# A change to a kernel

A Trainium2 kernel in raw Bass. Each change is traced through the code before it is run; then its result is given, and at the end why.

## The inputs

From the reference program:

~~~python
D_MODEL = 1024
BATCH = 1
SEQ = 256
DEPTH = 1
HEAD_DIM = 64
MOBA_HEADS = 8
NSA_HEADS = 8
NSA_KV_HEADS = 2
NSA_GROUP = NSA_HEADS // NSA_KV_HEADS
MIX_WIDTH = (MOBA_HEADS + NSA_HEADS) * HEAD_DIM
MOBA_BLOCK = 256
MOBA_TOPK = 3
NSA_CMP_LEN = 32
NSA_CMP_STRIDE = 16
NSA_SLC_BLOCK = 64
NSA_SLC_TOPN = 16
NSA_WINDOW = 512
NSA_BRANCHES = 3
N_EXPERTS = 32
TOP_K = 4
D_FF = D_MODEL
SWIGLU_LIMIT = 7.0
SWIGLU_ALPHA = 1.702
MOE_ROW_BLOCK = 256
Q_BLOCK = 64
RMS_EPS = 1e-5
NEG_BIG = -1e30
NSA_GATE_COLS = NSA_BRANCHES * NSA_HEADS
IN_COLS = 3 * MOBA_HEADS * HEAD_DIM + NSA_HEADS * HEAD_DIM + 2 * NSA_BRANCHES * NSA_KV_HEADS * HEAD_DIM + NSA_GATE_COLS
kernel_name = 'hybrid_moba_nsa_moe_alibi'
_drawn_inputs = setup_inputs
def setup_inputs(seed: int = 0) -> dict:
    key = jax.random.key(seed)
    k = jax.random.split(key, 20)
    hd, L = HEAD_DIM, NSA_CMP_LEN
    def nrm(kk, shape, scale):
        return jax.random.normal(kk, shape, jnp.float32) * scale
    return {
        'x': nrm(k[0], (BATCH, SEQ, D_MODEL), 1.0),
        'attn_norm_g': 1.0 + nrm(k[1], (DEPTH, D_MODEL), 0.02),
        'w_in': nrm(k[2], (DEPTH, D_MODEL, IN_COLS), D_MODEL ** -0.5),
        'cmp_pe_k': nrm(k[3], (DEPTH, L, hd), 0.1),
        'cmp_pe_v': nrm(k[4], (DEPTH, L, hd), 0.1),
        'cmp_w1_k': nrm(k[5], (DEPTH, L * hd, hd), (L * hd) ** -0.5),
        'cmp_w2_k': nrm(k[6], (DEPTH, hd, hd), hd ** -0.5),
        'cmp_w1_v': nrm(k[7], (DEPTH, L * hd, hd), (L * hd) ** -0.5),
        'cmp_w2_v': nrm(k[8], (DEPTH, hd, hd), hd ** -0.5),
        'w_out': nrm(k[9], (DEPTH, MIX_WIDTH, D_MODEL), MIX_WIDTH ** -0.5),
        'ffn_norm_g': 1.0 + nrm(k[10], (DEPTH, D_MODEL), 0.02),
        'w_router': nrm(k[11], (DEPTH, D_MODEL, N_EXPERTS), D_MODEL ** -0.5),
        'b_router': nrm(k[12], (DEPTH, N_EXPERTS), 0.01),
        'w_up': nrm(k[13], (DEPTH, N_EXPERTS, D_MODEL, 2 * D_FF), D_MODEL ** -0.5),
        'b_up': nrm(k[14], (DEPTH, N_EXPERTS, 2 * D_FF), 0.01),
        'w_down': nrm(k[15], (DEPTH, N_EXPERTS, D_FF, D_MODEL), D_FF ** -0.5),
        'b_down': nrm(k[16], (DEPTH, N_EXPERTS, D_MODEL), 0.01),
        'final_norm_g': 1.0 + nrm(k[17], (D_MODEL,), 0.02),
    }
def setup_inputs(seed=0):
    import zlib
    import numpy as np
    out = dict(_drawn_inputs(seed))
    spreads = {}
    factors = {'cmp_pe_k': 3.153, 'b_up': 8.0, 'b_down': 8.0, 'final_norm_g': 2.872}
    for name, (base, spread) in spreads.items():
        noise = np.random.default_rng([zlib.crc32(name.encode()), seed]).standard_normal(out[name].shape)
        drawn = base * np.exp(spread * noise) if base else spread * noise
        out[name] = __import__('jax').numpy.asarray(drawn.astype(out[name].dtype))
    for name, factor in factors.items():
        out[name] = (out[name] * factor).astype(out[name].dtype)
    return out
~~~

## The kernel

This version passes the check below. Parts that the changes do not touch are left out, as marked.

~~~python
from contextlib import ExitStack
import concourse.bass as bass
from concourse import mybir
P = 128
ALU = mybir.AluOpType
ACT = mybir.ActivationFunctionType
AX = mybir.AxisListType
F32 = mybir.dt.float32
I32 = mybir.dt.int32
U32 = mybir.dt.uint32
ds = bass.ds
TOK = 64
# ... lines 13 to 17 left out
def hybrid_layer(nc, x, attn_norm_g, w_in, cmp_pe_k, cmp_pe_v, cmp_w1_k, cmp_w2_k, cmp_w1_v, cmp_w2_v, w_out,
                 ffn_norm_g, w_router, b_router, w_up, b_up, w_down, b_down, final_norm_g, out):
    _, S, D = x.shape
    E = w_router.shape[2]
    F = w_down.shape[2]
    HD = 64
# ... lines 24 to 49 left out
    UP_UNITS = 4
    DOWN_UNITS = 2
    EXPERT_UNITS = UP_UNITS + DOWN_UNITS
# ... lines 53 to 63 left out
    job_at = {n: i for i, n in enumerate(jobs)}
    last_job_of_chunk = {"vn": "vn1", "nq": "nq1", "kk": "kcvc", "mv": "mv1", "mq": "mq1", "mk": "mk3"}
    ctx = ExitStack()
    with ctx:
        def sb(name, shape, dt=F32):
            return ctx.enter_context(nc.sbuf_tensor(name, shape, dt))
        def sem(name):
            return ctx.enter_context(nc.semaphore(name))
        ps = ctx.enter_context(nc.psum_tensor("ps", [P, 8, 512], F32))
# ... lines 73 to 91 left out
        xt = sb("xt", [P, NT, D])
# ... lines 93 to 98 left out
        sq_sum = sb("sq_sum", [P, 6, 4])
        ms = sb("ms", [P, 6])
        root = sb("root", [P, 6])
        rstd = sb("rstd", [P, 6])
        eps = sb("eps", [P, 1])
# ... lines 104 to 107 left out
        at = [0]
        BUP_AT = 2680
        def carve(n, *dims):
            a = work[:, at[0]:at[0] + n]
            at[0] += n
            assert at[0] <= WORK
# ... lines 114 to 136 left out
        at[0] = BUP_AT
        R = [carve(2 * LP * 15, 2, LP, 15) for _ in range(2)]
        hx = carve(64)
        assert at[0] <= BUP_AT + 1024
# ... lines 141 to 148 left out
        attention_end = at[0]
        at[0] = 0
# ... lines 151 to 153 left out
        yv = carve(512)
# ... lines 155 to 160 left out
        WT = work[2 * E:3 * E, at[0] - 144:at[0] + 112]
        top = carve(16, 2, 8)
        top4 = carve(16, 2, 8)
        splits = [None, work[:, at[0]:at[0] + P]]
# ... lines 165 to 171 left out
        assert at[0] == BUP_AT
        bup = carve(1024)
        bd = bup[2 * E:3 * E]
        sel = carve(64)
        eye2 = carve(32)
        pcol = carve(2)
        pm = carve(128, 2, 64)
# ... lines 179 to 184 stand in the diff
        more_k = carve(MORE)
        flag = carve(MORE)
        nflag = carve(1)
        rank = carve(MORE)
        iota_o = carve(NOV)
        split0 = work[:, at[0]:at[0] + P]
# ... lines 191 to 197 left out
        at[0] = max(at[0], attention_end)
        pw = carve(256, 2, 128)
        wr = pw.rearrange("p n t -> p (n t)").rearrange("p (k e) -> p k e", e=E)
        cT = carve(256, 2, 128)
        br = cT[:, 0, 0:E]
        prmT = cT[:, 1, 0:48]
# ... lines 204 to 211 left out
        XG, XTB = 0, 1
# ... lines 213 to 217 left out
        OUT = [[4, 5], [6, 7]]
# ... lines 219 to 224 left out
        last_half_in = {u: sem(f"last_half_in{u}") for u in (3, 5)}
# ... lines 226 to 244 left out
        squared = [sem(f"squared{h}") for h in range(2)]
        rooted = sem("rooted")
        dve_chain = sem("dve_chain")
        ms_ready = sem("ms_ready")
        rstd_ready = sem("rstd_ready")
# ... lines 250 to 315 left out
        a_ready = sem("a_ready")
        aT_done = sem("aT_done")
        aT_read = sem("aT_read")
        down_used = sem("down_used")
        y_read = sem("y_read")
        cT_done = sem("cT_done")
# ... lines 322 to 327 stand in the diff
        x_v = x.rearrange("o (n p) d -> (o n) p d", p=P)
        out_v = out.rearrange("o (n p) d -> (o n) p d", p=P)
        win_v = w_in.rearrange("o (k p) n -> p (o k) n", p=P)
        up_v = w_up.rearrange("o e (u p j) f -> (o e) u p (j f)", p=P, j=4)
        down_v = w_down.rearrange("o e (p j) d -> (o e) p (j d)", p=P)
        def win_unit(c, k):
# ... lines 334 to 361 left out
        def single(g):
            return extra[:, :] if g in EXTRAS else ring[:, slot_of(g), :]
        def same_place(g):
            return [f for f in range(EXPERT_UNITS * E)
# ... lines 366 to 368 left out
        def loaded_by(g):
            return once_in[UNITS] if g in EXTRAS else place_in[slot_of(g)]
        def arrivals(last):
            return sum(2 if UNITS <= g < HALF_END else 1 for g in same_place(last)
                       if UNITS <= g <= last and not EXPERT_UNITS * PAIRED <= g < EXPERT_UNITS * LATE)
        def single_in(g):
            if g < UNITS:
                return once_in[g], 32 if g in (0, 6, 8, UNITS - 1) else 16
            return loaded_by(g), 16 * arrivals(g)
        def pair_at(c, i):
            return (slot_of(EXPERT_UNITS * LOOPED) // 2 + 3 * c + i) % PAIRS
# ... lines 380 to 385 left out
        def _(sp):
            for n in range(NT):
                sp.dma_start(xt[:, n, :], x_v[n]).then_inc(x_in[n], 16)
            def load_win(c, half, lo, n, at):
                k = slice(4 * half, 4 * half + 4)
                place = ring[:, spot(CHUNKS.index(c)), 0:KD * chunk_width[c]].rearrange("p (k n) -> p k n", k=KD)
                sp.dma_start(place[:, k, at:at + n], win_v[:, k, lo:lo + n]).then_inc(win_in[c][half], 16)
            nq = ring[:, spot(CHUNKS.index("nq")), :].rearrange("p (k n) -> p k n", k=KD)
            for q in range(4):
                k = slice(2 * q, 2 * q + 2)
# ... lines 396 to 409 left out
            def load_unit(e, u, place, loaded):
                part = slice(u % 2 * UNIT, u % 2 * UNIT + UNIT)
                if u < UP_UNITS:
                    sp.dma_start(place, up_v[ds(e, 1), u // 2].rearrange("a p f -> p (a f)")[:, part])\
                      .then_inc(loaded, 16)
                else:
                    sp.dma_start(place, down_v[ds(e, 1)].rearrange("a p f -> p (a f)")[:, part])\
                      .then_inc(loaded, 16)
            def half_of(place, half):
                return place[:, half * UNIT // 2:(half + 1) * UNIT // 2]
            def load_half(e, u, half, at, loaded):
                part = slice(u % 2 * UNIT + half * UNIT // 2, u % 2 * UNIT + (half + 1) * UNIT // 2)
                rows = up_v[ds(e, 1), u // 2] if u < UP_UNITS else down_v[ds(e, 1)]
                sp.dma_start(at, rows.rearrange("a p f -> p (a f)")[:, part]).then_inc(loaded, 16)
            def load_pair(e, i, place, loaded):
                if i < 2:
                    sp.dma_start(place, up_v[ds(e, 1), i].rearrange("a p f -> p (a f)")).then_inc(loaded, 16)
                else:
                    sp.dma_start(place, down_v[ds(e, 1)].rearrange("a p f -> p (a f)")).then_inc(loaded, 16)
# ... lines 429 to 436 left out
            for u, c in enumerate(CHUNKS):
                if c == "mv":
                    load_half(1, 2, 0, half_of(single(8), 0), once_in[8])
# ... lines 440 to 444 left out
                if u == 0:
                    load_half(0, 0, 0, half_of(single(0), 0), once_in[0])
                    load_half(1, 5, 1, half_of(single(UNITS + 1), 1), place_in[spot(0)])
                else:
                    load_unit(0, u, single(u), once_in[u])
            def used(g):
                b, u = g // EXPERT_UNITS, g % EXPERT_UNITS
                if u < UP_UNITS:
                    sp.wait_ge(up_used, b * UP_UNITS + u + (b > 0))
                else:
                    sp.wait_ge(down_used, b * DOWN_UNITS + u - UP_UNITS + 1)
            sp.wait_ge(job_done, job_at["om10"] + 1)
            load_half(1, 0, 0, half_of(single(6), 0), once_in[6])
            sp.wait_ge(job_done, job_at["om11"] + 1)
            load_half(1, 0, 1, half_of(single(6), 1), once_in[6])
            sp.wait_ge(pv_done, NSLOT)
            load_unit(1, 1, single(7), once_in[7])
            load_half(1, 2, 1, half_of(single(8), 1), once_in[8])
            load_half(0, 0, 1, aside, once_in[0])
            sp.wait_ge(half_done, 3)
            load_half(1, 3, 0, half_of(single(9), 0), once_in[9])
            sp.wait_ge(half_done, 5)
            load_half(1, 3, 1, half_of(single(9), 1), once_in[9])
# ... lines 468 to 471 left out
            load_half(1, 5, 0, half_of(single(UNITS + 1), 0), place_in[spot(0)])
            sp.wait_ge(first_half_used, 2)
            load_half(2, 0, 0, half_of(single(UNITS + 2), 0), place_in[spot(1)])
            used(1)
            load_half(2, 0, 1, half_of(single(UNITS + 2), 1), place_in[spot(1)])
            def half_used(g):
                b, u = g // EXPERT_UNITS, g % EXPERT_UNITS
                if u < UP_UNITS:
                    sp.wait_ge(first_half_used, b * UP_UNITS + u + 1)
                else:
                    sp.wait_ge(first_down_used, b * DOWN_UNITS + u - UP_UNITS + 1)
            for g in range(UNITS + 3, HALF_END):
                half_used(user_of_place(g))
                load_half(g // EXPERT_UNITS, g % EXPERT_UNITS, 0, half_of(single(g), 0), loaded_by(g))
                used(user_of_place(g))
                load_half(g // EXPERT_UNITS, g % EXPERT_UNITS, 1, half_of(single(g), 1), loaded_by(g))
            for g in range(HALF_END, PAIRED * EXPERT_UNITS):
                used(user_of_place(g))
                load_unit(g // EXPERT_UNITS, g % EXPERT_UNITS, single(g), loaded_by(g))
            def load_pairs(b, c):
                for i in range(3):
                    if i == 0:
                        sp.wait_ge(up_used, b * UP_UNITS + (4 - 2 * UP_UNITS))
                    elif i == 1:
                        sp.wait_ge(down_used, b * DOWN_UNITS + (2 - 2 * DOWN_UNITS))
                    else:
                        sp.wait_ge(up_used, b * UP_UNITS + (2 - UP_UNITS))
                    load_pair(b, i, pair_place(pair_at(c, i)), pair_in[pair_at(c, i)])
            for b in range(PAIRED, LOOPED):
                for i in range(3):
                    used(user_of_place(EXPERT_UNITS * b + 2 * i + 1))
                    load_pair(b, i, pair_place(pair_at(b - LOOPED, i)), pair_in[pair_at(b - LOOPED, i)])
            with sp.Fori(0, (LATE - LOOPED) // CYCLE) as m:
                for r in range(CYCLE):
                    load_pairs(m * CYCLE + (LOOPED + r), r)
            for b in range(LATE - (LATE - LOOPED) % CYCLE, LATE):
                load_pairs(b, (b - LOOPED) % CYCLE)
# ... lines 509 to 515 stand in the diff
                    load_unit(b, u, single(g), loaded_by(g))
            used(EXTRAS[-1])
            sp.dma_start(gfin, final_norm_g.rearrange("(o d) -> o d", o=1).partition_broadcast(P)
                         .rearrange("p o d -> p (o d)")).then_inc(gfin_in, 16)
            sp.wait_ge(ovi_ready, 1)
            more = sp.value_load(ovi[0:1, 2 * NOV:2 * NOV + 1], min_val=0, max_val=NOV)
            with sp.If(more > 0):
                with sp.Fori(0, more) as o:
                    e = sp.value_load(ovi[0:1, ds(o, 1)], min_val=0, max_val=E - 1)
                    sp.wait_ge(down_used, o * DOWN_UNITS + E * DOWN_UNITS)
                    for u in range(EXPERT_UNITS):
                        load_unit(e, u, ring[:, spot(6 + u), :], place_in[spot(6 + u)])
            for half in range(2):
                h = slice(512 * half, 512 * half + 512)
# ... lines 530 to 535 left out
        def _(pool):
# ... lines 537 to 542 left out
            pool.memset(eps[:], EPS).then_inc(ident_ready, 1)
# ... lines 544 to 593 left out
        def _(act):
# ... lines 595 to 600 left out
            act.activation(root[:, 5:6], ident[:, 0:1], ACT.Sqrt)
            def square(n):
                act.wait_ge(x_in[n], 16)
                act.activation(xs[:, n, :], xt[:, n, :], ACT.Square, accum_out=sq_sum[:, n, 0:1]).then_inc(squared[0], 1)
            def take_root(j):
                act.wait_ge(ms_ready, j - 1)
                act.activation(root[:, j:j + 1], ms[:, j:j + 1], ACT.Sqrt, scale=1.0 / D, bias=eps[:]).then_inc(rooted, 1)
# ... lines 608 to 610 left out
            for k in range(4, 8):
                t = act.activation(xT[:, k, 0:P], ps[:, XB[1], (k - 4) * P:(k - 3) * P], ACT.Copy, scale=gaT[:, k:k + 1])
            t.then_inc(xT_ready[1], 1)
            square(1)
            act.wait_ge(squared[0], 2)
            act.activation(root[:, 0:2], sq_sum[:, 0:2, 0], ACT.Sqrt, scale=1.0 / D, bias=eps[:]).then_inc(rooted, 2)
            def read_job(name):
# ... lines 618 to 622 left out
                if kind in ("mq", "nq"):
                    t = act.activation((mqT if kind == "mq" else nqT)[:, 2 * n:2 * n + 2, :], pair, ACT.Copy,
                                       scale=-HD ** -0.5)
                elif name == "mk0":
                    t = act.activation(mkT[:, 0:2, :], pair, ACT.Copy)
                elif kind == "mk":
                    t = act.activation(mkT[:, n, :], b[:, 0:S], ACT.Copy)
                elif kind == "mv":
                    t = act.activation(mv[:, n, :], b, ACT.Copy)
                elif kind == "ks":
                    t = act.activation(kT, pair, ACT.Copy)
                elif kind == "vn":
                    act.activation(vn[:, n, :], b[:, 0:256], ACT.Copy)
                    t = act.activation(gtmp[:, n, :], b[:, 256:280], ACT.Exp, scale=-1.0)
                elif kind == "cm":
                    act.wait_ge(const_ready, 7)
                    for g in range(G):
                        k = slice(g * HD, (g + 1) * HD)
                        act.activation(kcT[k, 16 * g:16 * g + NC], b[k, 0:NC], ACT.Copy)
                    for g in range(G):
                        for r in range(2):
                            k = slice(64 * g + 32 * r, 64 * g + 32 * r + 32)
                            t = act.activation(vc[k, r, g * HD:(g + 1) * HD], b[k, HD + g * HD:HD + (g + 1) * HD],
                                               ACT.Copy)
                elif kind == "ct":
                    t = act.activation(pcT, pair, ACT.Copy)
# ... lines 649 to 653 left out
            def exp_z(s, m):
                q = (s % 2) * 2 + m
                act.wait_ge(z_done, 2 * s + m + 1)
                act.activation(z[:, q, 0:P], z[:, q, 0:P], ACT.Exp, bias=zmin[:, q, 0:1], scale=-1.0,
                               accum_out=zsum[:, q, 0:1])
                act.activation(z[:, q, P:3 * P], z[:, q, P:3 * P], ACT.Exp, bias=zmin[:, q, 1:2], scale=-1.0,
                               accum_out=zsum[:, q, 1:2]).then_inc(exp_done, 1)
            def read_pT(s, m):
# ... lines 662 to 664 left out
                act.activation(pT[:, m, :], ps[:, TB[m], 0:3 * P], ACT.Copy).then_inc(pT_read, 1)
            for s in range(NSLOT + 1):
                if s == NSA_SLOTS + 1:
                    act.wait_ge(cpv_done, 1)
                    act.activation(oT[:, 2:4, :], ps[:, OB[1], :].rearrange("p (k q) -> p k q", k=2), ACT.Copy)\
# ... lines 670 to 675 left out
                if s == NSLOT - 1:
                    act.wait_ge(pv_done, NSLOT - 2)
                    act.activation(oT[:, 4:6, :], ps[:, OB[0], :].rearrange("p (k q) -> p k q", k=2), ACT.Copy)\
                       .then_inc(moba01_read, 1)
                for name in jobs_of_slot.get(s, []):
# ... lines 681 to 686 left out
                    if name == "cm1":
                        act.wait_ge(gelu_t, 1)
                        act.activation(hsq[:, 0:30], ht[:, 0:30], ACT.Exp, scale=-2.0 * 0.7978845608028654)\
                           .then_inc(gelu_exp, 1)
                    if name == "cs":
                        act.wait_ge(cz_ready, 1)
                        act.activation(cz_h[:, :, :, 0:NC], cz_h[:, :, :, 0:NC], ACT.Exp, scale=-1.0)\
                           .then_inc(cexp_done, 1)
            act.wait_ge(pv_done, NSLOT)
            act.activation(oT[:, 7, :], ps[:, SB[1], 0:S], ACT.Copy).then_inc(moba3_read, 1)
            act.activation(root[:, 5:6], ident[:, 0:1], ACT.Sqrt)
            for a in range(4):
                act.activation(eye2[a * E:a * E + E, :], ident[a * E:a * E + E, a * E:a * E + E], ACT.Copy)\
                   .then_inc(eye2_ready, 1)
            act.wait_ge(eye2_ready, 4)
            act.activation(sel[0:2 * E], eye2[0:2 * E, 0:1].broadcast_to([2 * E, TOK]), ACT.Copy).then_inc(sel_ready, 1)
            def square_part(j, part, n, lo, hi):
                if j == 3:
                    act.wait_ge(squared[0], 3 + part)
                act.activation(dump[part][:, 0:hi - lo], xt[:, n, lo:hi], ACT.Square, accum_out=sq_sum[:, j, part:part + 1])\
                   .then_inc(squared[0], 1)
            def read_x2T(n, k0, k1, bank, turned):
                act.wait_ge(xT_ps, turned)
                act.activation(x2T[:, k0:k1, n * P:(n + 1) * P],
                               ps[:, bank, 0:(k1 - k0) * P].rearrange("p (k q) -> p k q", q=P), ACT.Copy)\
# ... lines 712 to 718 left out
            take_root(2)
# ... lines 720 to 727 left out
            act.activation(splits[1], ps[:, COLUMNS[1], P:2 * P], ACT.Copy).then_inc(columns_read[1], 1)
            take_root(3)
            act.wait_ge(td_ready, 1)
            act.activation(texp, tdiff, ACT.Exp).then_inc(te_ready, 1)
            def read_xg(b):
                act.wait_ge(xg_done, b + 1)
                act.activation(xg.rearrange("q (j p) -> q j p", j=4),
                               ps[:, XG, :].rearrange("q (p j) -> q j p", j=4), ACT.Copy)\
                   .then_inc(xg_read, 1)
# ... lines 737 to 743 stand in the diff
                act.activation(cT, ps[:, XG, 0:256].rearrange("p (n q) -> p n q", n=2), ACT.Copy).then_inc(cT_read, 1)
                act.wait_ge(aT_done, b + 1)
# ... lines 746 to 753 stand in the diff
                   .then_inc(sel_ready, 1)
            act.wait_ge(xg_done, 1)
            for i in range(2):
                act.activation(xg.rearrange("q (j p) -> q j p", j=4)[:, i::2],
                               ps[:, XG, :].rearrange("q (p j) -> q j p", j=4)[:, i::2], ACT.Copy)\
                   .then_inc((first_copied, xg_read)[i], 1)
            act.activation(root[:, 5:6], ident[:, 0:1], ACT.Silu)
# ... lines 761 to 763 left out
            read_rest(0, False)
            def run(i):
# ... lines 766 to 768 left out
                read_rest(i, True)
            with act.Fori(1, TAIL) as i:
                run(i)
            act.wait_ge(wT_done, 1)
            act.activation(WT, ps[2 * E:3 * E, XTB, 128:384], ACT.Copy).then_inc(wT_read, 1)
            with act.Fori(TAIL, E - 1) as i:
                run(i)
            act.wait_ge(last_swi, 1)
            act.activation(t2[:, :, 0:64], t1[:, :, 0:64], ACT.Silu, scale=ALPHA).then_inc(last_sig, 1)
# ... lines 778 to 784 stand in the diff
                with act.Fori(0, more) as o:
                    e = act.value_load(ovi[0:1, ds(o, 1)], min_val=0, max_val=E - 1)
                    select(o + E, e)
                    read_xg(o + E)
                    silu(o + E)
                    read_rest(o + E, True)
# ... lines 791 to 809 stand in the diff
                act.wait_ge(scaled_by_g, half + 1)
                act.activation(xs[:, 0, h], xs[:, 0, h], ACT.Copy, scale=rstd[:, 4:5]).then_inc(fin_act, 1)
        @block.tensor
        def _(pe):
            def warm(n):
                for _ in range(n):
# ... lines 816 to 819 left out
            def transposes(src, n, ks, bank):
                for i, k in enumerate(ks):
# ... lines 822 to 851 left out
            def job(name):
# ... lines 853 to 859 left out
                elif kind in ("mq", "mk"):
# ... lines 861 to 863 left out
                elif kind == "mv":
                    t = along(b, "mv", int(name[2]), 0, 512)
                elif name == "nq0":
                    for k in range(KD):
# ... lines 868 to 874 left out
                        for a in range(2):
                            for g in range(G):
                                t = pe.matmul(b[g * HD:(g + 1) * HD, a * S:(a + 1) * S],
                                              win_unit("nq", k)[:, g * S + a * HD:g * S + (a + 1) * HD], xT[:, k, :],
                                              start=(k == 0 and a == 0), stop=(k == KD - 1), skip_group_check=True)
                elif name == "nq1":
                    for a in range(2):
                        o = (2 + a) * HD
                        for k in range(KD):
                            x_k = normed(k)
                            for g in range(G):
                                t = pe.matmul(b[g * HD:(g + 1) * HD, a * S:(a + 1) * S],
                                              win_unit("nq", k)[:, g * S + o:g * S + o + HD], x_k,
                                              start=(k == 0), stop=(k == KD - 1), skip_group_check=True)
                elif kind == "kc":
                    for a in range(2):
                        t = across(b[:, a * S:(a + 1) * S], "kk", lambda w: w[:, a * P:(a + 1) * P])
                elif kind == "ks":
                    for a in range(2):
                        t = across(b[:, a * S:(a + 1) * S], "kk", lambda w: w[:, (2 + a) * P:(3 + a) * P])
                elif kind == "vn":
                    t = along(b[:, 0:280], "vn", int(name[2]), 0, 280)
                elif name == "cm1":
                    pe.wait_ge(cmpw_in, 64)
                    pe.wait_ge(r_ready, 4)
                    for c in range(LP):
                        for i, w in enumerate((w1k, w1v)):
                            t = pe.matmul(b[i * HD:(i + 1) * HD, 0:30], w[:, c, :], R[i][:, :, c, :],
                                          start=(c == 0), stop=(c == LP - 1), skip_group_check=True)
                elif name == "cm2":
# ... lines 905 to 911 left out
                elif kind == "cs":
# ... lines 913 to 917 left out
                elif kind == "ct":
# ... lines 919 to 923 left out
                elif kind == "om":
# ... lines 925 to 961 left out
            def values(s):
# ... lines 963 to 966 left out
                first = slots[s] in (("slc", 0), ("slc", 2), ("moba", 0), ("moba", 2), ("moba", 3))
                for m in range(2):
                    pe.matmul(out_of(s, m), head_of(s, m)[2](0), pT[:, m, 0:S], start=first, stop=True,
                              skip_group_check=True)
                for m in range(2):
                    t = pe.matmul(out_of(s, m)[:, P:S], head_of(s, m)[2](1), pT[:, m, S:S + P], start=False, stop=True,
                                  skip_group_check=True)
                t.then_inc(pv_done, 1)
            def compressed_values():
                wait_job_read(pe, "ct")
                for j in range(HG):
                    t = pe.matmul(ps[:, OB[j // 2], (j % 2) * S:(j % 2) * S + S], vc[:, j % 2, :], pcT[:, j // 2, :],
                                  start=False, stop=True, skip_group_check=True)
# ... lines 980 to 998 left out
            def columns(n, ks, ready, end):
                pe.wait_ge(x2T_ready, ready)
                for k in ks:
                    g = k % 4 * E
                    t = pe.matmul(ps[g:g + E, COLUMNS[n], P:2 * P], wr[:, k, :], x2T[:, k, n * P:(n + 1) * P],
                                  start=(k < 4), stop=(k + 4 >= end), skip_group_check=True)
                return t
            def route(n, ks, ready):
                pe.wait_ge(x2T_ready, ready)
                for k in ks:
                    pe.matmul(ps[:, LOGITS[n], 0:E], x2T[:, k, n * P:(n + 1) * P], wr[:, k, :],
                              start=(k == ks[0]), stop=False, skip_group_check=True)
            def fold(n, start):
                pe.wait_ge(columns_read[n], 1)
                pe.wait_ge(eye2_ready, 4)
                pe.matmul(ps[:, LOGITS[n], 0:E], splits[n], eye2[:, :], start=start, stop=True, skip_group_check=True)\
                  .then_inc(logits_done, 1)
            def keep_warm(n):
                for _ in range(n):
                    pe.matmul(ps[:, OUT[0][0], 0:P], ident[:, :], ones[:], start=True, stop=True)
            def gather_tile(n):
                for h in range(2):
                    t = pe.matmul(ps[h * 64:(h + 1) * 64, XG, :], pm[:, n, :], xt[:, n, h * 512:(h + 1) * 512],
                                  start=(n == 0), stop=(n == 1), skip_group_check=True)
                return t
            def gather(b, first=False):
                pe.wait_ge(pm_ready, b + 1)
                if not first:
                    pe.wait_ge(y_read, b - 1)
# ... lines 1028 to 1030 left out
            def gather_turn(b):
                pe.wait_ge(xg_read, b + 1)
                for j in range(4):
                    t = pe.transpose(ps[:, XTB, j * P:(j + 1) * P], xg[:, j * P:(j + 1) * P], ident[:, :])
                t.then_inc(xgT_done, 1)
            def up_bias(b, prev):
                pe.wait_ge(sel_ready, b + 1)
                if prev:
                    pe.wait_ge(aT_read, b * 2)
                for a in range(2):
                    for h in range(2):
                        t = pe.matmul(UP[h * 64:h * 64 + 64, a, :], sel[a * E:a * E + E],
                                      bup[a * E:a * E + E, :].rearrange("e (p h x) -> e p h x", h=2, x=8)[:, :, h, :],
                                      start=True, stop=False, skip_group_check=True)
                t.then_inc(bias_used, 1)
            def up_first(unit):
                for i, k in enumerate((0, 2, 3, 4, 5, 6, 7, 1)):
                    if i < 3:
                        pe.wait_ge(first_xgT, i + 1)
                    elif k == 5:
                        pe.wait_ge(xgT_read, 1)
                    row = aside if k == 1 else unit(k // 2)[:, k % 2 * 2 * F:(k % 2 + 1) * 2 * F]
                    row = row.rearrange("k (p h x) -> k p h x", h=2, x=8)
                    for a in range(2):
                        for h in range(2):
                            t = pe.matmul(UP[h * 64:h * 64 + 64, a, :], xgT[:, k, :], row[:, a * 64:(a + 1) * 64, h, :],
                                          start=False, stop=(k == 1), skip_group_check=True)
                    t.then_inc(first_half_used if k % 2 == 0 else up_used, 1)
            def up(b, prev, unit, last=False, halves=False):
                up_bias(b, prev)
                pe.wait_ge(xgT_read, b + 1)
                for u in range(UP_UNITS):
                    w = unit(u)
                    for j in range(2):
                        k = 2 * u + j
                        if last and k == KD - 1:
                            pe.wait_ge(last_half_in[u], 16)
                        row = w[:, j * 2 * F:(j + 1) * 2 * F].rearrange("k (p h x) -> k p h x", h=2, x=8)
                        for a in range(2):
                            for h in range(2):
                                t = pe.matmul(UP[h * 64:h * 64 + 64, a, :], xgT[:, k, :],
                                              row[:, a * 64:(a + 1) * 64, h, :],
                                              start=False, stop=(k == KD - 1), skip_group_check=True)
                            if last and k == KD - 1 and a == 0:
                                t.then_inc(half_up, 1)
                        if halves and j == 0:
                            t.then_inc(first_half_used, 1)
                    t.then_inc(up_used, 1)
            def combine_turn(b, ahead):
                pe.wait_ge(pw_ready, b + 1)
                pe.wait_ge(xg_read, b + 1 + ahead)
                for n in range(NT):
                    t = pe.transpose(ps[:, XG, n * P:(n + 1) * P], pw[:, n, :], ident[:, :])
                t.then_inc(cT_done, 1)
            def act_turn(b):
                pe.wait_ge(a_ready, b + 1)
                for j in range(4):
# ... lines 1088 to 1101 stand in the diff
                                          w[:, j * D + h * 512:j * D + (h + 1) * 512],
                                          start=(u == 0 and j == 0), stop=(u == DOWN_UNITS - 1 and j == 3),
                                          skip_group_check=True)
# ... lines 1105 to 1119 stand in the diff
                    pe.wait_ge(pair_in[i], pair_loaded(m, c, u // 2))
                    return ring[:, 2 * i + u % 2, :]
                return unit
            def in_singles(b):
                def unit(u):
                    pe.wait_ge(*single_in(EXPERT_UNITS * b + u))
                    return single(EXPERT_UNITS * b + u)
                return unit
            def run(b, unit, table_read=None, halves=False):
                up(b, True, unit, halves=halves)
                gather(b + 1)
                combine(b - 1)
# ... lines 1132 to 1136 left out
                down(b, unit, halves=halves)
            table = ps[:, XTB, :]
# ... lines 1139 to 1160 left out
            def down_bias():
                pe.wait_ge(late_in, 16)
                for n in range(NT):
                    for h in range(2):
                        pe.matmul(ps[:, OUT[n][h], :], WT[:, n * P:(n + 1) * P], bd[:, h * 512:(h + 1) * 512],
                                  start=False, stop=True, skip_group_check=True)
            def residual():
                for n in range(NT):
                    for h in range(2):
                        pe.matmul(ps[:, OUT[n][h], :], ident[:, :], xt[:, n, h * 512:(h + 1) * 512],
                                  start=False, stop=True, skip_group_check=True)
# ... lines 1172 to 1179 left out
            columns(0, range(0, 4), 1, 8)
            columns(0, range(4, 8), 2, 8).then_inc(columns_done, 1)
# ... lines 1182 to 1185 left out
            columns(1, range(0, 4), 3, 6)
# ... lines 1187 to 1191 left out
            columns(1, range(4, 6), 4, 6).then_inc(columns_done, 1)
# ... lines 1193 to 1204 left out
            for i, j in enumerate((0, 2, 3, 1)):
# ... lines 1206 to 1210 left out
            gather(1, first=True)
# ... lines 1212 to 1214 left out
            down(0, in_singles(0), halves=True)
            up(1, True, in_singles(1), halves=True)
            gather(2)
            combine(0, first=True)
# ... lines 1219 to 1221 left out
            down(1, in_singles(1), halves=True)
            for b in range(2, LOOPED):
                run(b, in_singles(b) if b < PAIRED else in_pairs(0, b - LOOPED), halves=b < HALVED)
# ... lines 1225 to 1230 left out
                    down_bias()
                if b == TAIL + 3:
                    residual()
                run(b, in_pairs((b - LOOPED) // CYCLE, (b - LOOPED) % CYCLE) if b < LATE else in_singles(b), table_read)
            last = in_singles(E - 1)
            up(E - 1, True, last, last=True)
# ... lines 1237 to 1244 stand in the diff
                    def over(u):
                        late = max(f for f in range(EXPERT_UNITS * E) if f not in EXTRAS and slot_of(f) == spot(6 + u))
                        pe.wait_ge(place_in[spot(6 + u)], o * 16 + (16 + 16 * arrivals(late)))
                        return ring[:, spot(6 + u), :]
                    gather(o + E)
                    gather_turn(o + E)
# ... lines 1251 to 1253 left out
                    down(o + E, over)
                    combine(o + E)
        @block.vector
        def _(dve):
# ... lines 1258 to 1262 left out
            def mean(j, parts, k=2):
                for h, count in parts:
                    dve.wait_ge(squared[h], count)
                dve.tensor_reduce(ms[:, j:j + 1], sq_sum[:, j, 0:k], AX.X, ALU.add).then_inc(ms_ready, 1)
            def invert(j):
                dve.wait_ge(rooted, j + 1)
                dve.reciprocal(rstd[:, j:j + 1], root[:, j:j + 1]).then_inc(rstd_ready, 1)
                dve.wait_ge(rstd_ready, j + 1)
            def add(n, half, bank):
                h = slice(512 * half, 512 * half + 512)
                return dve.tensor_tensor(xt[:, n, h], ps[:, bank, :], xt[:, n, h], ALU.add)
# ... lines 1274 to 1282 left out
            for k in range(7):
                w = 1 << k
                link(dve.tensor_scalar(cols[:, w:2 * w], cols[:, 0:w], float(w), None, ALU.add))
            link(dve.transpose(lane, cols[:, 0:32]))
            for q in range(1, 4):
                part = lane[32 * q:32 * q + 32, 0:1]
                link(dve.tensor_scalar(part, part, 32.0 * q, None, ALU.add))
# ... lines 1290 to 1295 left out
            dve.wait_ge(rooted, 2)
            dve.reciprocal(rstd[:, 0:2], root[:, 0:2]).then_inc(rstd_ready, 2)
            dve.wait_ge(rstd_ready, 2)
            dve.tensor_tensor(rdiag, ident[:].unsqueeze(1).broadcast_to([P, NT, P]),
                              rstd[:, 0:2].unsqueeze(2).broadcast_to([P, NT, P]), ALU.mult).then_inc(rdiag_ready, 1)
# ... lines 1301 to 1314 left out
            def gelu_tail():
                dve.wait_ge(gelu_exp, 1)
                link(dve.tensor_scalar(hsq[:, 0:30], hsq[:, 0:30], 1.0, None, ALU.add))
                link(dve.reciprocal(hsq[:, 0:30], hsq[:, 0:30]))
                k = slice(0, HD)
                dve.tensor_tensor(hTk[k, 0:30], hsq[k, 0:30], hx[k, 0:30], ALU.mult).then_inc(gelu_done, 1)
                dve.wait_ge(const_ready, 7)
                k = slice(HD, 2 * HD)
# ... lines 1323 to 1328 left out
            def compressed_softmax():
# ... lines 1330 to 1332 left out
                link(dve.tensor_reduce(csum, cv, AX.X, ALU.add))
                link(dve.tensor_scalar(csum, csum, 1e-30, None, ALU.max))
                link(dve.reciprocal(crec, csum))
# ... lines 1336 to 1342 left out
            def shift(s, m):
# ... lines 1344 to 1350 left out
                dve.tensor_tensor_reduce(z[:, q, 0:P], b[:, 0:P], tabs[:, i, P:2 * P], 1.0, 3e38,
                                         ALU.add, ALU.min, zmin[:, q, 0:1])
                dve.tensor_tensor_reduce(z[:, q, P:3 * P], b[:, P:3 * P], tabs[:, i, :], 1.0, 3e38,
                                         ALU.add, ALU.min, zmin[:, q, 1:2]).then_inc(z_done, 1)
# ... lines 1355 to 1368 left out
            for s in range(NSLOT + 1):
# ... lines 1370 to 1392 left out
                for name in jobs_of_slot.get(s, []):
# ... lines 1394 to 1431 left out
                    if name[:2] == "om":
                        dve.wait_ge(job_done, j + 1)
                        add(int(name[2]), int(name[3]), PJ[j % 2]).then_inc(read, 1)
# ... lines 1435 to 1471 left out
            dve.tensor_tensor_reduce(dump[1][:, 256:512], xt[:, 1, 768:1024], xt[:, 1, 768:1024], 1.0, 0.0,
                                     ALU.mult, ALU.add, sq_sum[:, 3, 2:3]).then_inc(squared[1], 1)
# ... lines 1474 to 1497 left out
            def swiglu(b):
                dve.wait_ge(up_used, b * UP_UNITS + UP_UNITS)
# ... lines 1500 to 1503 left out
                dve.scalar_tensor_tensor(out=av, in0=t3, scalar=1.0, in1=t2, op0=ALU.add, op1=ALU.mult)\
                   .then_inc(a_ready, 1)
            def swiglu_last(b):
                lo, hi = slice(0, 64), slice(64, P)
# ... lines 1508 to 1511 left out
                dve.wait_ge(up_used, b * UP_UNITS + UP_UNITS)
# ... lines 1513 to 1516 left out
                dve.scalar_tensor_tensor(out=av[:, :, lo], in0=t3[:, :, lo], scalar=1.0, in1=t2[:, :, lo],
                                         op0=ALU.add, op1=ALU.mult).then_inc(last_swi, 1)
# ... lines 1519 to 1521 left out
                dve.scalar_tensor_tensor(out=av[:, :, hi], in0=t3[:, :, hi], scalar=1.0, in1=t2[:, :, hi],
                                         op0=ALU.add, op1=ALU.mult).then_inc(a_ready, 1)
            def read_aT(b):
                dve.wait_ge(aT_done, b + 1)
                dve.tensor_scalar(aT[:, 2:4, :], UP[:, 1, 0:256].rearrange("p (a q) -> p a q", a=2), 1.0 / ALPHA, None,
                                  ALU.mult)\
                   .then_inc(aT_read, 1)
            for i, j in enumerate((0, 2, 3, 1)):
                dve.wait_ge(*((first_turned, i + 1) if i < 3 else (xgT_done, 1)))
                dve.tensor_tensor(xgT.rearrange("p (h j) t -> p j h t", h=2)[:, j],
# ... lines 1532 to 1536 left out
            link(dve.tensor_reduce(tsum, texp, AX.X, ALU.add))
            link(dve.reciprocal(trec, tsum))
# ... lines 1539 to 1563 left out
            def over_counts():
                dve.wait_ge(table_done, 1)
                link(dve.tensor_copy(cnt[0:E], ps[0:E, XTB, 64:65]))
                link(dve.tensor_tensor(flag[0:E], cnt[0:E].broadcast_to([E, MORE]), more_k[0:E], ALU.is_gt))
                dve.tensor_reduce(nflag[0:E], flag[0:E], AX.X, ALU.add).then_inc(nflag_ready, 1)
            def over_ranks():
                dve.wait_ge(table_done, 2)
                link(dve.tensor_copy(cnt[0:E], ps[0:E, XTB, 0:1]))
                link(dve.tensor_scalar(rank[0:E], more_k[0:E], 1.0 / CAP, -1.0, ALU.mult, ALU.add))
                link(dve.tensor_scalar(rank[0:E], rank[0:E], cnt[0:E], None, ALU.add))
# ... lines 1574 to 1577 left out
                link(dve.tensor_reduce(Rk[0:E], Rsel[0:E].rearrange("p k i -> p i k"), AX.X, ALU.add))
# ... lines 1579 to 1581 left out
                dve.tensor_reduce(Rb[0:E], Rsel[0:E].rearrange("p k i -> p i k"), AX.X, ALU.add)\
                   .then_inc(rsel_ready, 2)
            def over_list():
                dve.wait_ge(table_done, 3)
                link(dve.tensor_copy(ovt, ps[:, XTB, 64:65 + 2 * NOV]))
# ... lines 1587 to 1590 left out
            for i, step in enumerate((over_counts, over_ranks, over_list)):
# ... lines 1592 to 1602 left out
            with dve.If(more > 0):
                with dve.Fori(0, more) as o:
# ... lines 1605 to 1612 left out
                    weigh(o + E, e, lambda n: pcol[:, n:n + 1])
                    read_xgT(o + E)
                    swiglu(o + E)
                    read_aT(o + E)
                    dve.wait_ge(comb_done, o + E + 1)
            def total(n, half):
# ... lines 1619 to 1625 stand in the diff
                dve.scalar_tensor_tensor(out=xs[:, 1, h], in0=total(1, half), scalar=rstd[:, 5:6],
# ... lines 1627 to 1637 stand in the diff
        'ffn_norm_g', 'w_router', 'b_router', 'w_up', 'b_up', 'w_down', 'b_down', 'final_norm_g']
def kernel(**inputs):
    import numpy as _np
    import concourse.bacc as _bacc
    from concourse import mybir as _mybir
    from concourse.bass_utils import run_bass_kernel_spmd as _run
# ... lines 1644 to 1654 left out
~~~

## The check

Each version is built for the chip and then run in the instruction-level simulator with its race detector on. The run must end, and the outputs must be finite and agree with the reference within bounds. A version can fail by a data race, a semaphore race, a deadlock, NaN or inf, wrong values, a read of memory that it has not written, or a refusal by the build. The simulator fills memory that was never written with NaN and refuses most reads of bytes that still belong to an earlier tile.

## Change 1, to the kernel above

~~~diff
--- before.py
+++ after.py
@@ -179,6 +179,7 @@
         xg = carve(512)
         aT = yv.rearrange("p (a b) -> p a b", a=4)
         xgT = carve(512, 8, 64)
+        y_last = xgT.rearrange("p k t -> p (k t)")
         dump = [xg, xgT.rearrange("p a b -> p (a b)")]
         cnt = carve(1)
         ecol = carve(1)
@@ -322,6 +323,9 @@
         cT_read = sem("cT_read")
         comb_done = sem("comb_done")
         half_summed = sem("half_summed")
+        piece_done = sem("piece_done")
+        one_summed = sem("one_summed")
+        piece_read = sem("piece_read")
         scaled_by_g = sem("scaled_by_g")
         fin_act = sem("fin_act")
         fin_dve = sem("fin_dve")
@@ -509,7 +513,12 @@
             for g in range(EXPERT_UNITS * LATE, EXPERT_UNITS * E):
                 b, u = g // EXPERT_UNITS, g % EXPERT_UNITS
                 used(user_of_place(g))
-                if b == E - 1 and u in last_half_in:
+                if b == E - 1 and u == EXPERT_UNITS - 1:
+                    for half, loaded in enumerate((loaded_by(g), last_half_in[u])):
+                        columns = slice(half * 512, half * 512 + 512)
+                        sp.dma_start(single(g).rearrange("p (j d) -> p j d", j=4)[:, :, columns],
+                                     down_v[b].rearrange("p (j d) -> p j d", j=8)[:, 4:8, columns]).then_inc(loaded, 16)
+                elif b == E - 1 and u in last_half_in:
                     load_half(b, u, 0, half_of(single(g), 0), loaded_by(g))
                     load_half(b, u, 1, half_of(single(g), 1), last_half_in[u])
                 else:
@@ -737,7 +746,7 @@
             def silu(b):
                 act.wait_ge(swi, b * 2 + 1)
                 act.activation(t2, t1, ACT.Silu, scale=ALPHA).then_inc(sig_done, 1)
-            def read_rest(b, prev):
+            def read_rest(b, prev, last=False):
                 act.wait_ge(cT_done, b + 1)
                 if prev:
                     act.wait_ge(comb_done, b)
@@ -746,8 +755,14 @@
                 act.activation(aT[:, 0:2, :], UP[:, 0, 0:256].rearrange("p (a q) -> p a q", a=2), ACT.Copy,
                                scale=1.0 / ALPHA)\
                    .then_inc(aT_read, 1)
+                if last:
+                    act.wait_ge(piece_done, 1)
+                    act.activation(y_last[:, 0:256], ps[:, XG, 0:256], ACT.Copy).then_inc(piece_read, 1)
                 act.wait_ge(down_used, b * DOWN_UNITS + DOWN_UNITS)
-                act.activation(yv, ps[:, XG, :], ACT.Copy).then_inc(y_read, 1)
+                if last:
+                    act.activation(y_last[:, 256:512], ps[:, XTB, 0:256], ACT.Copy).then_inc(y_read, 1)
+                else:
+                    act.activation(yv, ps[:, XG, :], ACT.Copy).then_inc(y_read, 1)
             def select(b, e):
                 act.wait_ge(bias_used, b)
                 act.activation(sel[0:2 * E], eye2[0:2 * E, ds(e, 1)].broadcast_to([2 * E, TOK]), ACT.Copy)\
@@ -778,7 +793,7 @@
             act.wait_ge(swi, (E - 1) * 2 + 1)
             act.activation(t2[:, :, 64:P], t1[:, :, 64:P], ACT.Silu, scale=ALPHA).then_inc(sig_done, 1)
             act.activation(root[:, 5:6], ident[:, 0:1], ACT.Sqrt)
-            read_rest(E - 1, True)
+            read_rest(E - 1, True, last=True)
             act.wait_ge(ovi_ready, 1)
             more = act.value_load(ovi[0:1, 2 * NOV:2 * NOV + 1], min_val=0, max_val=NOV)
             with act.If(more > 0):
@@ -791,19 +806,17 @@
                     act.wait_ge(comb_done, o + E + 1)
                 act.activation(root[:, 5:6], ident[:, 0:1], ACT.Sqrt)
             def square_sum(n, half, out):
-                if (n, half) != (1, 1):
-                    act.wait_ge(half_summed, 2 * n + half + 1)
-                else:
-                    act.wait_ge(comb_done, E)
                 act.activation(out, ps[:, OUT[n][half], :], ACT.Square, accum_out=sq_sum[:, 4 + n, half:half + 1])\
                    .then_inc(squared[0], 1)
             flat = work[:, 0:3 * 512].rearrange("p (a b) -> p a b", a=3)
+            act.wait_ge(half_summed, 1)
             square_sum(0, 0, flat[:, 0, :])
-            square_sum(0, 1, flat[:, 1, :])
-            square_sum(1, 0, flat[:, 2, :])
-            take_root(4)
-            square_sum(1, 1, dump[1])
-            take_root(5)
+            square_sum(1, 0, flat[:, 1, :])
+            act.wait_ge(comb_done, E)
+            square_sum(0, 1, flat[:, 2, :])
+            square_sum(1, 1, dump[0])
+            act.wait_ge(ms_ready, 3)
+            act.activation(root[:, 4:6], ms[:, 4:6], ACT.Sqrt, scale=1.0 / D, bias=eps[:]).then_inc(rooted, 1)
             act.wait_ge(rstd_ready, 5)
             for half in range(2):
                 h = slice(512 * half, 512 * half + 512)
@@ -1088,14 +1101,12 @@
                     t = pe.transpose(UP[:, j // 2, (j % 2) * P:(j % 2 + 1) * P], av[:, j, :],
                                      ident[:, :])
                 t.then_inc(aT_done, 1)
-            def down(b, unit, last=False, halves=False):
+            def down(b, unit, halves=False):
                 pe.wait_ge(aT_read, b * 2 + 2)
                 pe.wait_ge(cT_read, b + 1)
                 for u in range(DOWN_UNITS):
                     w = unit(UP_UNITS + u)
                     for j in range(4):
-                        if last and (u, j) == (1, 2):
-                            pe.wait_ge(last_half_in[UP_UNITS + u], 16)
                         for h in range(2):
                             t = pe.matmul(ps[h * 64:(h + 1) * 64, XG, :],
                                           aT[:, j, u * 64:u * 64 + 64],
@@ -1105,15 +1116,53 @@
                         if halves and j == 1:
                             t.then_inc(first_down_used, 1)
                     t.then_inc(down_used, 1)
-            def combine(b, first=False, last=False):
+            def combine(b, first=False):
                 pe.wait_ge(y_read, b + 1)
                 for n in range(NT):
                     for h in range(2):
                         t = pe.matmul(ps[:, OUT[n][h], :], cT[h * 64:(h + 1) * 64, n, :], yv[h * 64:(h + 1) * 64, :],
                                       start=first, stop=True, skip_group_check=True)
-                        if last and (n, h) != (1, 1):
-                            t.then_inc(half_summed, 1)
                 t.then_inc(comb_done, 1)
+            def down_last(unit):
+                def products(w, u, j, piece):
+                    for q in range(2):
+                        at = j * D + piece * 512 + q * 256
+                        t = pe.matmul(ps[q * 64:(q + 1) * 64, (XG, XTB)[piece], 0:256], aT[:, j, u * 64:u * 64 + 64],
+                                      w[:, at:at + 256], start=(u == 0 and j == 0), stop=(u == 1 and j == 3),
+                                      skip_group_check=True)
+                    return t
+                pe.wait_ge(aT_read, E * 2)
+                pe.wait_ge(cT_read, E)
+                w = unit(UP_UNITS)
+                for j in range(4):
+                    for piece in range(2):
+                        t = products(w, 0, j, piece)
+                t.then_inc(down_used, 1)
+                w = unit(UP_UNITS + 1)
+                for j in range(4):
+                    t = products(w, 1, j, 0)
+                t.then_inc(piece_done, 1)
+                pe.wait_ge(last_half_in[UP_UNITS + 1], 16)
+                for j in range(4):
+                    t = products(w, 1, j, 1)
+                t.then_inc(down_used, 1)
+            def combine_last():
+                for piece in range(2):
+                    if piece == 0:
+                        pe.wait_ge(piece_read, 1)
+                    else:
+                        pe.wait_ge(y_read, E)
+                    for i in range(2):
+                        for n in range(2):
+                            q = (n + i) % 2
+                            t = pe.matmul(ps[:, OUT[n][piece], q * 256:q * 256 + 256], cT[q * 64:q * 64 + 64, n, :],
+                                          y_last[q * 64:q * 64 + 64, piece * 256:piece * 256 + 256],
+                                          start=False, stop=True, skip_group_check=True)
+                            if i == 0:
+                                t.then_inc(one_summed, 1)
+                        if i == 0:
+                            pe.wait_ge(one_summed, 2 * piece + 2)
+                    t.then_inc((half_summed, comb_done)[piece], 1)
             def in_pairs(m, c):
                 def unit(u):
                     i = pair_at(c, u // 2)
@@ -1237,8 +1286,8 @@
             combine(E - 2)
             combine_turn(E - 1, 0)
             act_turn(E - 1)
-            down(E - 1, last, last=True)
-            combine(E - 1, last=True)
+            down_last(last)
+            combine_last()
             more = pe.value_load(ovi[0:1, 2 * NOV:2 * NOV + 1], min_val=0, max_val=NOV)
             with pe.If(more > 0):
                 with pe.Fori(0, more) as o:
@@ -1619,7 +1668,7 @@
                 return ps[:, OUT[n][half], :]
             def scale_by_g(half):
                 h = slice(512 * half, 512 * half + 512)
-                dve.wait_ge(squared[0], 7 + half)
+                dve.wait_ge(squared[0], 7 + 2 * half)
                 dve.tensor_tensor(xs[:, 0, h], total(0, half), gfin[:, h], ALU.mult).then_inc(scaled_by_g, 1)
             def finish(half):
                 h = slice(512 * half, 512 * half + 512)
@@ -1627,11 +1676,12 @@
                                          in1=gfin[:, h], op0=ALU.mult, op1=ALU.mult).then_inc(fin_dve, 1)
             dve.wait_ge(gfin_in, 16)
             scale_by_g(0)
-            mean(4, ((0, 8),))
             scale_by_g(1)
-            invert(4)
-            mean(5, ((0, 10),))
-            invert(5)
+            dve.wait_ge(squared[0], 10)
+            dve.tensor_reduce(ms[:, 4:6], sq_sum[:, 4:6, 0:2], AX.X, ALU.add).then_inc(ms_ready, 1)
+            dve.wait_ge(rooted, 5)
+            dve.reciprocal(rstd[:, 4:6], root[:, 4:6]).then_inc(rstd_ready, 1)
+            dve.wait_ge(rstd_ready, 5)
             finish(0)
             finish(1)
 _INS = ['x', 'attn_norm_g', 'w_in', 'cmp_pe_k', 'cmp_pe_v', 'cmp_w1_k', 'cmp_w2_k', 'cmp_w1_v', 'cmp_w2_v', 'w_out',
~~~

### Trace

1. Hunks in order.
- `y_last`: a flat [P,512] view of `xgT`.
- Three semaphores: `piece_done`, `one_summed`, `piece_read`.
- SP: expert 31 unit 5 (g=191) is loaded as two column halves instead of two j halves.
- ACT `read_rest(last=True)`: reads XG 0:256 into `y_last[:,0:256]`, then XTB 0:256 into `y_last[:,256:512]`.
- ACT tail: square order (0,0),(1,0),(0,1),(1,1), waits regrouped, `dump[0]` replaces `dump[1]`, one root for columns 4:6.
- PE: `down` and `combine` lose `last`; `down_last` and `combine_last` are added.
- DVE: `scale_by_g` waits 7 + 2*half; one reduce and one reciprocal for both token tiles.

2. The load. The whole unit was `down_v[e]` columns 4096:8192, which is j 4..7 of 1024 each. The new source `[:, 4:8, columns]` is [128,4,512] and the destination `single(g)` viewed as j=4 is [128,4,512], columns 0:512 then 512:1024. Each lands at the address the whole load would give. Half 0 adds 16 to `loaded_by(191)`, the same single count that `arrivals` assigns; half 1 adds 16 to `last_half_in[5]`. Unit 3 takes the `elif`, still met by the wait in `up`. Each wait needs the full 16 of one DMA, so no partial count is trusted.

3. Does PE read a column before it lands? `unit(UP_UNITS + 1)` waits for half 0; piece 0 reads `j*D + q*256` for 256 columns, at most j*D+512. Piece 1 starts at j*D+512, behind `wait_ge(last_half_in[5], 16)`. Unit 4 is waited for whole, before both pieces. Closed.

4. PSUM in `down_last`. Piece 0 goes to XG (bank 0), piece 1 to XTB (bank 1); q selects partitions 0:64 or 64:128. `start` is set at u=0, j=0 for each of the four (bank, q) pairs. By the Trainium skill's PSUM page, a starting matmul clears bits in its bank over the quadrants it writes, here 0-1 or 2-3, so no group clears another. Each accumulates 8 products.

5. Is XTB free? Its last ordinary use is `gather_turn(E-1)`, read by DVE `read_xgT(31)`. `up(E-1)` waits `xgT_read` 32 before this point. The table steps and the `WT` read belong to the TAIL iterations; their exact waits are partly left out, but later `gather_turn` calls already overwrote the bank there. XG held the transposed weights; `pe.wait_ge(cT_read, E)` covers ACT's read.

6. ACT reads XG after `piece_done` while PE writes XTB: banks 0 and 1, no collision. It reads XTB after `down_used` 64; the increments are 63 after u=0 and 64 after piece 1. All 128 partitions by 256 columns are written in both.

7. Is `xgT` free when `y_last` is written? Its readers are `up(31)` matmuls, before `piece_done` on PE; the skill's TensorE page says matmuls complete in program order. DVE's write precedes them by `xgT_read`. `aT` shares `yv`, and PE still reads `aT` for piece 1, so writing `yv` there would have been a race; `y_last` avoids it. Position: BUP_AT 2680 + 1024 + 64 + 32 + 2 + 128 = 3930 for `xg`, then 4442:4954 for `xgT`, if nothing is carved between the printed lines. Either way, it lies above BUP_AT, clear of `flat` (0:1536).

8. Algebra of `combine_last`. `y_last[q*64+t, piece*256+x]` is y[t, piece*512+q*256+x]. It is added to `OUT[n][piece]` columns q*256+x with `cT` rows q*64.., which hold the same weights in both halves, as the old h loop used. The four (n,q) pairs per piece are each visited once: i=0 gives (0,0),(1,1); i=1 gives (0,1),(1,0). Bits are set over all 512 columns by the first combine, so `start=False` adds.

9. Row tiles. K=64 at partitions 0 or 64 means two row tiles, and the skill's PSUM page makes unordered writes from different row tiles of one tiling mode into one bank and quadrant an error. For i=0 the banks are 4 and 6 for piece 0. For i=1, bank 4 is written by the other row tile, behind `wait_ge(one_summed, 2)`; both i=0 matmuls carry an increment. Piece 1 uses banks 5 and 7 with count 4. Between pieces the banks differ. `combine(E-2)` wrote these banks too, but the later `aT_done`→`aT_read` round trip separates them. Closed.

10. Cycles? ACT: `piece_done` 1, `piece_read` 1, `down_used` 64, `y_read` 32. PE raises `piece_done` and `down_used` without needing `piece_read`, then waits `piece_read` 1 and `y_read` 32. No loop. `comb_done` is 31 after `combine(E-2)`, which ACT's `read_rest(31)` wants, and 32 at the end.

11. ACT squares. `half_summed` 1 comes on piece 0's fourth matmul, so banks 4 and 6 are final; PE then writes 5 and 7. After `comb_done` 32 banks 5 and 7 are read. Removed waits: `half_summed` 2 and 3, replaced by these. `flat[:,1]` is now written once `half_summed` is 1: could a reader remain there? The remaining PE reads are `cT` (carved late) and `y_last`, both outside. `act_turn` and `aT` reads finished earlier. `dump[0]` is `xg`, 512 wide, last read by `gather_turn(31)`, complete.

12. `squared[0]` starts the tail at 6. It becomes 7 (bank 4), 8 (bank 6), 9 (bank 5), 10 (bank 7). DVE reads bank 4 after 7 while ACT is on 6 or later, and bank 5 after 9 while ACT is on 7. With the old wait of 8 it would have collided; 7 + 2*half gives 9. `finish` reads 6 and 7 after `rstd_ready` 5, hence after all squares.

13. Statistics. `ms_ready` was 2 after means 2 and 3, now 3. `rooted` was 4, now 5. `rstd_ready` was 4, now 5, and DVE and ACT both wait 5. Reduce: [128,2,2] to [128,2], each of the four sums written by a waited activation. Shapes match `root[:,4:6]` and bias [P,1].

14. Overflow path. `gather(o+E)` writes XG after PE passed `y_read` 32, so ACT's reads of XG and XTB are over. DVE rewrites `xgT` after `xgT_done`, later than `combine_last` on PE. Both ACT and DVE wait `comb_done` inside the loop before the tail, and `half_summed` stays 1. `combine(o+E)` and `down` need no `last`. Its first K=64 matmuls meet banks written by `combine_last`, but several cross-engine waits lie between.

15. Build: the operands are fp32, partition starts 0 or 64, N=256; `columns` in SP is local to that function. Three extra semaphores are small; the total is left out.

16. No fault found. The riskiest access is the second row tile's add into an `OUT` bank, closed by `pe.wait_ge(one_summed, 2 * piece + 2)`; next is ACT filling `y_last` during piece 1, closed by separate bytes and banks. The forecast is that the version should pass.

Verdict before the run: it passes the check (chance of passing: 90 in 100).

### Result

The version passed the check. It also gave the right result on a Trainium2 chip.

## Why change 1 passed

A near version failed with a data race:

~~~text
PsumBankConflict: PSUM bank conflict (core 0): PE WRITE(ps) and the earlier PE WRITE(ps) both use PSUM bank 4, partitions 0-31, and nothing orders them: the earlier instruction is PE instruction #2790 and engine PE is only synchronized with PE instructions through #2781. PSUM collision: two Tensor Engine matmuls from different row tiles (stationary operands at SBUF partitions 0 and 64, tiling mode 64x128) write the same PSUM bank quadrant (partitions 0-127 and 0-127) without ordering. The PE array runs different row tiles of one tiling mode concurrently; on trn2 this is NRT error 1004 (PSUM_COLLISION) at 4 or more fp32 columns per matmul and silently wrong sums at 1-2 columns.
[cut]
~~~

From that version to this one:

~~~diff
--- before.py
+++ after.py
@@ -325,4 +325,5 @@
         half_summed = sem("half_summed")
         piece_done = sem("piece_done")
+        one_summed = sem("one_summed")
         piece_read = sem("piece_read")
         scaled_by_g = sem("scaled_by_g")
@@ -1152,8 +1153,14 @@
                     else:
                         pe.wait_ge(y_read, E)
-                    for n, q in ((0, 0), (1, 1), (0, 1), (1, 0)):
-                        t = pe.matmul(ps[:, OUT[n][piece], q * 256:q * 256 + 256], cT[q * 64:q * 64 + 64, n, :],
-                                      y_last[q * 64:q * 64 + 64, piece * 256:piece * 256 + 256],
-                                      start=False, stop=True, skip_group_check=True)
+                    for i in range(2):
+                        for n in range(2):
+                            q = (n + i) % 2
+                            t = pe.matmul(ps[:, OUT[n][piece], q * 256:q * 256 + 256], cT[q * 64:q * 64 + 64, n, :],
+                                          y_last[q * 64:q * 64 + 64, piece * 256:piece * 256 + 256],
+                                          start=False, stop=True, skip_group_check=True)
+                            if i == 0:
+                                t.then_inc(one_summed, 1)
+                        if i == 0:
+                            pe.wait_ge(one_summed, 2 * piece + 2)
                     t.then_inc((half_summed, comb_done)[piece], 1)
             def in_pairs(m, c):
~~~

The place most likely to break is the new sum in `combine_last`. In the old `combine`, `h` chose both the `cT` rows and the bank `OUT[n][h]`, so a bank met only one row tile. Now `q` chooses the row tile and `piece` the bank, so each bank takes `cT` rows 0:64 and rows 64:128.

The deciding rule is in the Trainium skill's PSUM page and in the message: matmuls of different row tiles of one tiling mode may not write one bank and quadrant at the same time, even in disjoint columns, and software must order them.

This version runs (n,q) = (0,0), (1,1) first, in banks 4 and 6 for piece 0. Each does `t.then_inc(one_summed, 1)`, and `pe.wait_ge(one_summed, 2 * piece + 2)` holds (0,1) and (1,0), which swap the tiles, until the count is 2. Piece 1 does the same in banks 5 and 7 with 4.

The near version had the same four products in the same order, without the semaphore. Its message names bank 4 and stationary operands at partitions 0 and 64, with nothing ordering them. The pair is likely (0,0) and (0,1) of piece 0, since (1,1) writes bank 6. This version ran clean in the simulator and gave the right result on the chip; the near version was not run on a chip.

The trace in hindsight. The forecast was right. Step 9 decided it, tracing tile, bank and counts 2 and 4. Step 11 has two false phrases. "The remaining PE reads are `cT` (carved late) and `y_last`": after `combine_last` PE also does `more = pe.value_load(ovi[...])`, and where `ovi` lies is not printed. `xg` "last read by `gather_turn`(31)": when `more > 0`, `gather_turn(o + E)` reads it again, and ACT's loop wait on `comb_done` at `o + E + 1` closes that. Step 5 leaned on left-out waits for the table and `WT`. Step 12's start of 6 was inferred from the old wait of 7. Step 7's offset needed no condition: the lines from `bup = carve(1024)` to `xgT = carve(512, 8, 64)` are printed with none left out between them. The pass settles the points of steps 5, 11 and 12 for the tested inputs, and the unprinted semaphore total of step 15.

To carry over. When a change re-splits K=64 matmuls of one tiling mode so that operands at partitions 0 and 64 both write one PSUM bank and quadrant, look for a completion increment and a PE wait, or an explicit PE drain, between the two row tiles; disjoint columns and queue order are not enough.
